# A change to a kernel

A Trainium2 kernel in Tile for eight cores. Each change is traced through the code before it is run; then its result is given, and at the end why.

## The inputs

From the reference program:

~~~python
D_MODEL = 1024
BATCH = 1
SEQ = 1024
DEPTH = 1
DEC_BATCH = 1
DEC_SEQ = 1024
PAST_LEN = 128
GRID_W = 64
N_ATTN_HEADS = 8
ATTN_HEAD_DIM = 64
D_ATTN = N_ATTN_HEADS * ATTN_HEAD_DIM
WIN_ROWS_MAX = 8
WIN_COLS = 16
D_SSD = D_MODEL
SSD_HEAD_DIM = 64
N_SSD_HEADS = D_SSD // SSD_HEAD_DIM
SSD_GROUPS = 2
SSD_HEADS_PER_GROUP = N_SSD_HEADS // SSD_GROUPS
SSD_STATE = 128
SSD_CONV_W = 5
SSD_CHUNK = 128
D_XBC = D_SSD + 2 * SSD_GROUPS * SSD_STATE
DT_MIN = 1e-3
DT_MAX = 1e-1
D_MIX = D_ATTN + D_SSD
D_IN = 3 * D_ATTN + D_SSD + D_XBC + 2 * N_SSD_HEADS
D_FF = 2816
FFN_CONV_W = 3
EPS = 1e-6
kernel_name = 'hybrid_natten_ssd_encoder'
_drawn_inputs = setup_float32
def setup_float32(seed: int = 0) -> dict:
    key = jax.random.key(0)
    ks = jax.random.split(key, 24)
    f32 = jnp.float32
    def nrm(k, shape, scale):
        return jax.random.normal(k, shape, f32) * scale
    def gain(k, shape):
        return 1.0 + 0.05 * jax.random.normal(k, shape, f32)
    dt0 = jnp.exp(jax.random.uniform(ks[12], (DEPTH, 2, N_SSD_HEADS), f32, math.log(DT_MIN), math.log(DT_MAX)))
    return {
        'x_prompt': nrm(ks[0], (BATCH, SEQ, D_MODEL), 1.0),
        'x_sample': nrm(ks[1], (DEC_BATCH, DEC_SEQ, D_MODEL), 1.0),
        'norm_mix_pre': gain(ks[2], (DEPTH, D_MODEL)),
        'norm_mix_post': gain(ks[3], (DEPTH, D_MODEL)),
        'w_in': nrm(ks[4], (DEPTH, D_MODEL, D_IN), D_MODEL ** -0.5),
        'attn_rpb': nrm(ks[5], (DEPTH, N_ATTN_HEADS, 2 * WIN_ROWS_MAX - 1, 2 * WIN_COLS - 1), 0.02),
        'attn_out_norm': gain(ks[6], (DEPTH, D_ATTN)),
        'ssd_conv_w': nrm(ks[7], (DEPTH, SSD_CONV_W, D_XBC), SSD_CONV_W ** -0.5),
        'ssd_conv_b': nrm(ks[8], (DEPTH, D_XBC), 0.02),
        'ssd_dt_bias': dt0 + jnp.log(-jnp.expm1(-dt0)),
        'ssd_a_log': jnp.log(jax.random.uniform(ks[9], (DEPTH, 2, N_SSD_HEADS), f32, 1.0, 16.0)),
        'ssd_d': gain(ks[10], (DEPTH, N_SSD_HEADS)),
        'ssd_norm': gain(ks[11], (DEPTH, D_SSD)),
        'w_out': nrm(ks[13], (DEPTH, D_MIX, D_MODEL), D_MIX ** -0.5),
        'norm_ffn_pre': gain(ks[14], (DEPTH, D_MODEL)),
        'norm_ffn_post': gain(ks[15], (DEPTH, D_MODEL)),
        'w_gate': nrm(ks[16], (DEPTH, D_MODEL, D_FF), D_MODEL ** -0.5),
        'w_up': nrm(ks[17], (DEPTH, D_MODEL, D_FF), D_MODEL ** -0.5),
        'ffn_conv_w': nrm(ks[18], (DEPTH, FFN_CONV_W, D_FF), FFN_CONV_W ** -0.5),
        'ffn_conv_b': nrm(ks[19], (DEPTH, D_FF), 0.02),
        'w_down': nrm(ks[20], (DEPTH, D_FF, D_MODEL), D_FF ** -0.5),
    }
def setup_float32(seed=0):
    import zlib
    import numpy as np
    out = dict(_drawn_inputs(seed))
    spreads = {}
    factors = {'attn_rpb': 6.246, 'ssd_d': 3.333, 'ffn_conv_b': 5.063, 'ssd_conv_b': 3.192}
    for name, (base, spread) in spreads.items():
        noise = np.random.default_rng([zlib.crc32(name.encode()), seed]).standard_normal(out[name].shape)
        drawn = base * np.exp(spread * noise) if base else spread * noise
        out[name] = __import__('jax').numpy.asarray(drawn.astype(out[name].dtype))
    for name, factor in factors.items():
        out[name] = (out[name] * factor).astype(out[name].dtype)
    return out
def setup_inputs():
    return {k: jnp.asarray(v).astype(jnp.bfloat16) for k, v in setup_float32(0).items()}
~~~

## The kernel

This version passes the check below.

~~~python
import numpy as np
import ml_dtypes
import concourse.bass as bass
from concourse import mybir
from concourse.kernels.custom_comms.operand import DstId, remote_transfer
from concourse.kernels.custom_comms.subchip_allgather import plan
from concourse.libnrt import PhysicalAddress, get_dma_mask_from_physical, logical_to_physical_core_id
BF = mybir.dt.bfloat16
F32 = mybir.dt.float32
AF = mybir.ActivationFunctionType
ALU = mybir.AluOpType
AX = mybir.AxisListType
SYNC = mybir.DependencyInfo(mybir.DependencyClass.Sync, mybir.DependencyReason.DATA)
NOSYNC = mybir.DependencyInfo(mybir.DependencyClass.NoSync, mybir.DependencyReason.DATA)
EPS = 1e-6
SEQ = 1024
DM = 1024
DFF = 2816
NF = DFF // 128
NEG = -30000.0
C_Q, C_K, C_V, C_DT, C_X, C_Z = 0, 128, 256, 384, 392, 776
NW = 1032
def input_shard_spec():
    return {}
def _const_bf():
    p = np.arange(128)
    q = p % 64
    start = np.clip(q - 8, 0, 48)
    kc = np.arange(64)
    inside = (kc[None, :] >= start[:, None]) & (kc[None, :] < start[:, None] + 16)
    cmask = np.where(inside, 0.0, NEG).astype(np.float32)
    return cmask.astype(ml_dtypes.bfloat16)
def _const_f32():
    p = np.arange(128)
    tu = (p[:, None] <= p[None, :]).astype(np.float32)
    tl = (p[:, None] >= p[None, :]).astype(np.float32)
    ones = np.ones((128, 128), np.float32)
    k = np.arange(128)
    m24 = ((k[:, None] < 24) & (k[:, None] % 8 == np.arange(8)[None, :])).astype(np.float32)
    half = np.full((128, 1), -0.5, np.float32)
    return np.concatenate([tu, tl, ones, m24, half], axis=1)
def _const_rows():
    out = np.zeros((96, 8, 1024), np.float32)
    for k in range(24):
        out[k, k % 8, :] = -1.0
    pair = (np.arange(1024) % 128) // 2
    for i in range(64):
        out[24 + i, 0:4, :] = np.where(pair < i, NEG, 0.0)
        out[24 + i, 4:8, :] = np.where(pair > i, NEG, 0.0)
    return out.astype(ml_dtypes.bfloat16)
def _const_l():
    out = np.zeros((128, 1024), np.float32)
    out[0:24] = 1.0
    pair = (np.arange(1024) % 128) // 2
    for i in range(64):
        out[56 + i] = pair == i
    return out.astype(ml_dtypes.bfloat16)
def _const_edge():
    m = np.ones((8, 4), np.float32)
    m[0, 0] = m[0, 2] = 0.0
    m[7, 1] = m[7, 3] = 0.0
    return m
def kernel(tc, ins, outs):
    nc = tc.nc
    V, S, G, T = nc.vector, nc.scalar, nc.gpsimd, nc.tensor
    groups = [list(range(8))]
    pid = nc.partition_id()
    quarter = pid % 4
    grp = quarter // 2
    par = pid % 2
    cbf_d = nc.inline_tensor(_const_bf(), name="cbf")
    cf_d = nc.inline_tensor(_const_f32(), name="cf32")
    crow_d = nc.inline_tensor(_const_rows(), name="crow")
    lrow_d = nc.inline_tensor(_const_l(), name="lrow")
    cedge_d = nc.inline_tensor(_const_edge(), name="cedge")
    toep_d = nc.dram_tensor("toep", [64, 30 * 127], BF)
    def w2(name):
        return ins[name][0]
    def chain(prev, cur):
        if prev is not None:
            tc.add_manual_dep(cur.ins, prev.ins.name, NOSYNC, reason="bank order")
        return cur
    with (
        tc.tile_pool(name="persist", bufs=1) as pp,
        tc.tile_pool(name="psum", bufs=2, space=bass.MemoryType.PSUM) as psp,
    ):
        def ps(tag, shape, dt=F32):
            return psp.tile(shape, dt, name="ps_" + tag, tag=tag)
        def exchange(dst, src, **how):
            with tc.collective(replica_groups=groups, shared_outs=[dst], sems=1) as cc:
                inc = cc.remote_dma_broadcast_einops(dst, src, remote_sem=cc.sems[0], **how)
                cc.wait_inc(cc.sems[0], inc, acquire=[dst])
        ident = pp.tile([128, 128], BF, name="ident")[:]
        avg5 = pp.tile([128, 128], BF, name="avg5")[:]
        avg10 = pp.tile([128, 128], BF, name="avg10")[:]
        cmask = pp.tile([128, 64], BF, name="cmask")[:]
        cf = pp.tile([128, 393], F32, name="cf_s")
        tu, tl, onesf, m24 = cf[:, 0:128], cf[:, 128:256], cf[:, 256:384], cf[:, 384:392]
        wout = pp.tile([128, 12, 1024], BF, name="wout", tag="wo")
        vecs = pp.tile([128, 64], F32, name="vecs")
        gb = pp.tile([128, 16], BF, name="gb")
        vecf = pp.tile([128, 88], F32, name="vecf")
        gpost = pp.tile([128, 1024], BF, name="gpost")
        xT = pp.tile([128, 8, 2, 130], BF, name="xT")
        RA = pp.tile([128, 8, 130], BF, name="RA")
        RS = pp.tile([128, 8, 260], BF, name="RS")
        MS = pp.tile([128, 8, 2, 130], BF, name="MS")
        sqa = pp.tile([128, 2, 4, 130], BF, name="sqa")
        epst = pp.tile([128, 1], F32, name="epst")
        nhalf = pp.tile([128, 1], F32, name="nhalf")
        V.memset(nhalf[:], -0.5)
        V.memset(epst[:], EPS)
        poolX = tc.tile_pool(name="xbuf", bufs=1, side="right")
        px = poolX.__enter__()
        poolA = tc.tile_pool(name="mixA", bufs=1, side="right")
        pa = poolA.__enter__()
        poolB = tc.tile_pool(name="mixB", bufs=1)
        pb = poolB.__enter__()
        xs_t = px.tile([128, 8, 1024], BF, name="xs_t", tag="xs")
        W = pa.tile([128, 8, NW], BF, name="W")
        hT = pa.tile([128, 8, 1024], BF, name="hT")
        raw = pa.tile([128, 3, 1028], BF, name="raw")
        rows0 = pb.tile([8, 128], BF, name="rows0")
        def vec_rows(name):
            return ins[name][0].rearrange("(r p) -> r p", p=128)
        G.dma_start(out=rows0[:], in_=vec_rows("norm_mix_pre"))
        win = w2("w_in").rearrange("(k p) c -> p k c", p=128)
        G.dma_start(out=W[:, :, 0:128], in_=win[:, :, bass.ds(quarter * 128, 128)])
        G.memset(ident, 1.0)
        G.affine_select(out=ident, in_=ident, pattern=[[1, 128]], compare_op=ALU.is_equal, fill=0.0,
                        base=0, channel_multiplier=-1)
        S.preload_act_table_set("natural_log_exp_and_others")
        V.memset(avg5, 1.0 / 512)
        V.memset(avg10, 1.0 / DM)
        def load_w(c0, n, off):
            nc.sync.dma_start(out=W[:, :, c0:c0 + n], in_=win[:, :, off])
        with tc.If(pid < 4) as cmp:
            for t in range(8):
                nc.sync.dma_start(out=xs_t[:, t, :], in_=ins["x_prompt"][0, t * 128:(t + 1) * 128, :])
        with cmp.Else():
            for t in range(8):
                nc.sync.dma_start(out=xs_t[:, t, :], in_=ins["x_sample"][0, t * 128:(t + 1) * 128, :])
        load_w(C_K, 128, bass.ds(quarter * 128 + 512, 128))
        load_w(C_V, 128, bass.ds(quarter * 128 + 1024, 128))
        load_w(C_DT, 4, bass.ds(quarter * 4 + 4096, 4))
        load_w(C_DT + 4, 4, bass.ds(quarter * 4 + 4112, 4))
        dtp_raw = pb.tile([128, 2, 2, 4], BF, name="dtp_raw")
        nc.sync.dma_start(out=dtp_raw[:, 0], in_=w2("ssd_dt_bias")[:, bass.ds(quarter * 4, 4)].partition_broadcast(128))
        nc.sync.dma_start(out=dtp_raw[:, 1], in_=w2("ssd_a_log")[:, bass.ds(quarter * 4, 4)].partition_broadcast(128))
        nc.sync.dma_start(out=cf[:], in_=cf_d[:, :])
        load_w(C_X + 256, 128, bass.ds(grp * 128 + par * 256 + 3584, 128))
        load_w(C_X, 256, bass.ds(quarter * 256 + 2560, 256))
        rows2 = pb.tile([88, 128], BF, name="rows2")
        rpbs = pb.tile([30, 127], BF, name="rpbs")
        V.memset(rpbs[:], 0.0)
        G.dma_start(out=rpbs[:, 48:79], in_=w2("attn_rpb").rearrange("h a b -> (h a) b")[bass.ds(quarter * 30, 30), :])
        G.dma_start(out=cmask, in_=cbf_d[:, :])
        G.dma_start(out=toep_d[:, :].rearrange("q (r c) -> r q c", r=30),
                    in_=rpbs[:].unsqueeze(1).to_broadcast([30, 64, 127]))
        rows1 = pb.tile([64, 128], BF, name="rows1")
        V.memset(rows1[:], 0.0)
        def rowload(dst, r0, n, src):
            G.dma_start(out=dst[r0:r0 + n, :], in_=src)
        cwv, cbv = w2("ssd_conv_w"), ins["ssd_conv_b"][0]
        offs = [quarter * 256, quarter * 256 + 128, grp * 128 + par * 256 + 1024]
        for i, o in enumerate(offs):
            rowload(rows1, 8 + 5 * i, 5, cwv[:, bass.ds(o, 128)])
            rowload(rows1, 28 + i, 1, cbv[bass.ds(o, 128)].unsqueeze(0))
        rowload(rows1, 32, 4, vec_rows("attn_out_norm"))
        rowload(rows1, 36, 8, vec_rows("ssd_norm"))
        rowload(rows1, 44, 8, vec_rows("norm_mix_post"))
        rowload(rows1, 52, 8, vec_rows("norm_ffn_pre"))
        bias = pb.tile([128, 15, 64], BF, name="bias")
        for h in range(2):
            src = bass.AP(toep_d, 63 + h * 15 * 127, [[30 * 127 - 1, 64], [127, 15], [1, 64]])
            G.dma_start(out=bias[64 * h:64 * h + 64, :, :], in_=src)
        load_w(C_Z, 256, bass.ds(quarter * 256 + 1536, 256))
        dsk = pb.tile([128, 2], BF, name="dsk")
        dvec = ins["ssd_d"][0]
        for h in range(2):
            src = dvec[bass.ds(quarter * 4, 4)].rearrange("(a b) -> b a", b=2)[h:h + 1, :]
            nc.sync.dma_start(out=dsk[64 * h:64 * h + 64, :], in_=src.partition_broadcast(64).squeeze(1))
        L = pb.tile([128, 1024], BF, name="L")
        qblk_t = pp.tile([128, 2, 8, 130], BF, name="qblk", tag="sq")
        qblk = qblk_t[:].rearrange("p a b c -> p (a b c)")[:, 0:2048].rearrange("p (r q) -> p r q", r=16)
        xtp = pb.tile([128, 8, 2, 384], BF, name="xtp")
        MA = pb.tile([128, 8, 130], BF, name="MA")
        V.memset(qblk, 0.0)
        for c in range(3):
            G.memset(raw[:, c, 0:2], 0.0)
            G.memset(raw[:, c, 1026:1028], 0.0)
        G.memset(xtp[:], 0.0)
        for t in (MA, MS):
            G.memset(t[:], 0.0)
        xres = pb.tile([128, 2, 1024], BF, name="xres")
        xh = pb.tile([4, 1024], BF, name="xh")
        edge = pb.tile([4, 1], F32, name="edge")
        fcw = w2("ffn_conv_w").rearrange("t (f p) -> t f p", p=128)
        for t in range(3):
            rowload(rows2, 22 * t, 22, fcw[t])
        rowload(rows2, 66, 22, vec_rows("ffn_conv_b"))
        g8 = pb.tile([128, 8], F32, name="g8")
        pg8 = ps("o", [128, 8], BF)
        ss = pb.tile([128, 8], F32, name="ss")
        zs = pb.tile([128, 2, 1024], BF, name="zs")
        rstd = pb.tile([128, 8], F32, name="rstd")
        def scale_w(c0, c1, after=None):
            for k in range(8):
                chain(after, V.tensor_scalar(out=W[:, k, c0:c1], in0=W[:, k, c0:c1], scalar1=g8[:, k:k + 1], scalar2=None, op0=ALU.mult))
        copies, lastt = [], [None]
        def front(t):
            xn = xs_t[:, t, :]
            if t not in (1, 3):
                S.activation(out=zs[:, 0, :], in_=xn, func=AF.Square, scale=1.0 / 32, accum_out=ss[:, t:t + 1])
            else:
                V.scalar_tensor_tensor(out=zs[:, 1, :], in0=xn, scalar=1.0 / DM, in1=xn, op0=ALU.mult, op1=ALU.mult,
                                       accum_out=ss[:, t:t + 1])
            S.activation(out=ss[:, t:t + 1], in_=ss[:, t:t + 1], func=AF.Ln, bias=epst[:])
            S.activation(out=rstd[:, t:t + 1], in_=ss[:, t:t + 1], func=AF.Exp, scale=-0.5)
            chain(copies[t - 2] if t >= 2 else None,
                  V.tensor_scalar(out=xn, in0=xn, scalar1=rstd[:, t:t + 1], scalar2=None, op0=ALU.mult))
            pt = ps("tp", [128, 8, 128], BF)
            for k in range(8):
                lastt[0] = T.transpose(out=pt[:, k, :], in_=xn[:, k * 128:(k + 1) * 128], identity=ident)
            copies.append(V.tensor_copy(out=hT[:, :, t * 128:(t + 1) * 128], in_=pt[:]))
            return copies[-1]
        last_mm = [None]
        def proj(c0, half, after=None):
            p = ps("pj", [128, 512])
            for k in range(8):
                last_mm[0] = T.matmul(out=p[:], lhsT=W[:, k, c0:c0 + 128], rhs=hT[:, k, half * 512:(half + 1) * 512],
                         start=(k == 0), stop=(k == 7))
                chain(after if k == 0 else None, last_mm[0])
            return p
        kT = pb.tile([128, 1024], BF, name="kT")
        VE = pb.tile([128, 8, 128], BF, name="VE")
        VO = pb.tile([128, 7, 128], BF, name="VO")
        dx = pb.tile([128, 8, 8], F32, name="dx")
        dtb = pb.tile([128, 8], F32, name="dtb")
        av = pb.tile([128, 8], F32, name="av")
        def b8(ap, n=8):
            return ap.unsqueeze(1).to_broadcast([128, n, 8])
        def vproj(t0, n):
            p = ps("pj", [128, 3, 136])
            prev = None
            for t in range(n):
                for k in range(8):
                    tok = (t0 + t) * 128
                    prev = chain(prev, T.matmul(out=p[:, t, :], lhsT=hT[:, k, tok:tok + 128],
                                                rhs=W[:, k, C_V:C_V + 136], start=(k == 0), stop=(k == 7)))
            S.activation(out=VE[:, t0:t0 + n, :], in_=p[:, 0:n, 0:128], func=AF.Copy)
            V.tensor_tensor(out=dx[:, t0:t0 + n, :], in0=p[:, 0:n, 128:136], in1=b8(dtb[:], n), op=ALU.add)
            return prev
        def qproj(hf):
            p = proj(C_Q, hf)
            for h in range(2):
                r = slice(64 * h, 64 * h + 64)
                c = S.activation(out=qblk[r, hf * 8:hf * 8 + 8, 64 * h:64 * h + 64],
                                 in_=p[r, :].rearrange("p (r q) -> p r q", q=64), func=AF.Copy, scale=0.125)
            return c
        def kproj(hf):
            p = proj(C_K, hf)
            V.tensor_copy(out=kT[:, hf * 512:(hf + 1) * 512], in_=p[:])
        for t in range(4):
            done = front(t)
        chain(lastt[0], T.transpose(out=pg8[:], in_=rows0[:], identity=ident[0:8, 0:8]))
        chain(done, V.tensor_copy(out=g8[:], in_=pg8[:]))
        scale_w(C_Q, C_K, done)
        qproj(0)
        for t in range(4, 8):
            done = front(t)
        scale_w(C_K, C_V, done)
        qcopy = qproj(1)
        kproj(0)
        scale_w(C_V, C_X, done)
        kproj(1)
        lastq = last_mm[0]
        Rr = px.tile([128, 8, 1024], BF, name="Rr", tag="xs")
        nc.sync.dma_start(out=L[:], in_=lrow_d[:, :])
        nc.sync.dma_start(out=Rr[32:128, :, :], in_=crow_d[:, :, :])
        pv = ps("o", [128, 64], BF)
        chain(lastq, T.transpose(out=pv[:], in_=rows1[:], identity=ident[0:64, 0:64]))
        V.tensor_copy(out=vecs[:], in_=pv[:])
        V.tensor_scalar(out=vecs[:, 8:32], in0=vecs[:, 8:32], scalar1=0.5, scalar2=None, op0=ALU.mult)
        dskf = pb.tile([128, 2], F32, name="dskf")
        chain(done, V.tensor_copy(out=dskf[:], in_=dsk[:]))
        dgD = pb.tile([128, 2, 128], BF, name="dgD")
        for i in range(2):
            V.tensor_scalar(out=dgD[:, i, :], in0=ident, scalar1=dskf[:, i:i + 1], scalar2=None, op0=ALU.mult)
        chain(done, V.tensor_tensor(out=bias[:], in0=bias[:], in1=cmask.unsqueeze(1).to_broadcast([128, 15, 64]), op=ALU.add))
        chain(done, V.tensor_copy(out=dtb[:], in_=dtp_raw[:, 0].rearrange("p a b -> p (a b)")))
        vproj(0, 3)
        vproj(3, 3)
        scale_w(C_X + 256, C_X + 384, done)
        scale_w(C_X, C_X + 256, done)
        scale_w(C_Z, NW, done)
        chain(qcopy, S.activation(out=av[:], in_=dtp_raw[:, 1].rearrange("p a b -> p (a b)"), func=AF.Exp))
        V.tensor_scalar(out=av[:], in0=av[:], scalar1=-1.0, scalar2=None, op0=ALU.mult)
        lastv = vproj(6, 2)
        nc.sync.dma_start(out=VO[0:64, :, :], in_=VE[64:128, 0:7, :])
        vo = nc.sync.dma_start(out=VO[64:128, :, :], in_=VE[0:64, 1:8, :])
        dl = pb.tile([128, 8, 8], F32, name="dl")
        dt = pb.tile([128, 8, 8], F32, name="dt")
        da = pb.tile([128, 8, 8], F32, name="da")
        ldt = pb.tile([128, 8, 8], F32, name="ldt")
        V.tensor_scalar(out=dl[:], in0=dx[:], scalar1=40.0, scalar2=None, op0=ALU.min)
        S.activation(out=dl[:], in_=dl[:], func=AF.Exp)
        S.activation(out=dl[:], in_=dl[:], func=AF.Ln, bias=1.0)
        V.tensor_tensor(out=dt[:], in0=dx[:], in1=dl[:], op=ALU.max)
        V.tensor_scalar(out=ldt[:], in0=dt[:], scalar1=1e-30, scalar2=None, op0=ALU.max)
        S.activation(out=ldt[:], in_=ldt[:], func=AF.Ln)
        V.tensor_tensor(out=da[:], in0=dt[:], in1=b8(av[:]), op=ALU.mult)
        V.tensor_scalar(out=da[:], in0=da[:], scalar1=-70.0, scalar2=None, op0=ALU.max)
        gps = ps("o", [128, 3, 64])
        daf = da[:].rearrange("p c k -> p (c k)")
        prev = None
        for i, m in enumerate((tu, tl, onesf)):
            prev = chain(prev, T.matmul(out=gps[:, i, :], lhsT=m, rhs=daf, start=True, stop=True))
        Gt = pb.tile([128, 8, 8], F32, name="Gt")
        Gs = pb.tile([128, 8, 8], F32, name="Gs")
        tot = pb.tile([128, 8, 8], F32, name="tot")
        gv = gps[:].rearrange("p i (c k) -> p i c k", c=8)
        V.tensor_copy(out=Gt[:, :, 0:4], in_=gv[:, 0, :, 0:4])
        V.tensor_copy(out=Gt[:, :, 4:8], in_=gv[:, 1, :, 4:8])
        V.tensor_copy(out=tot[:], in_=gv[:, 2])
        sp = pb.tile([128, 8, 56], BF, name="sp")
        rem = pb.tile([128, 8, 8], F32, name="rem")
        V.tensor_tensor(out=Gs[:], in0=Gt[:], in1=ldt[:], op=ALU.subtract)
        G.memset(sp[:], 0.0)
        for src, o in ((Gt, 0), (Gs, 32)):
            V.tensor_copy(out=sp[:, :, o:o + 8], in_=src[:])
            V.tensor_tensor(out=rem[:], in0=src[:], in1=sp[:, :, o:o + 8], op=ALU.subtract)
            V.tensor_copy(out=sp[:, :, o + 8:o + 16], in_=rem[:])
            V.tensor_tensor(out=sp[:, :, o + 16:o + 24], in0=rem[:], in1=sp[:, :, o + 8:o + 16], op=ALU.subtract)
        pr = ps("o", [56, 1024], BF)
        for c in range(8):
            T.transpose(out=pr[:, c * 128:(c + 1) * 128], in_=sp[:, c, :], identity=ident)
        arow = pb.tile([32, 1024], BF, name="arow")
        V.tensor_copy(out=arow[:], in_=pr[0:32, :])
        S.activation(out=L[32:56, :], in_=pr[32:56, :], func=AF.Copy)
        for b in range(8):
            V.tensor_scalar(out=Rr[0:32, b, :], in0=arow[:], scalar1=m24[0:32, b:b + 1], scalar2=None, op0=ALU.mult)
        Q2 = pb.tile([128, 8, 8], F32, name="Q2")
        Q3 = pb.tile([128, 8, 8], F32, name="Q3")
        Qt = pb.tile([128, 8, 8], F32, name="Qt")
        V.tensor_tensor(out=Q2[:], in0=tot[:], in1=Gt[:], op=ALU.subtract)
        S.activation(out=Q2[:], in_=Q2[:], func=AF.Exp)
        V.tensor_tensor(out=Q2[:], in0=Q2[:], in1=dt[:], op=ALU.mult)
        S.activation(out=Q3[:], in_=Gt[:], func=AF.Exp)
        S.activation(out=Qt[:], in_=tot[:], func=AF.Exp)
        exps, attl = [], []
        def attention(r2):
            O = ps("o", [128, 2, 128])
            prev = None
            for rr in range(2):
                r = r2 * 2 + rr
                rs = min(max(r - 4, 0), 8)
                ro = rs - r + 7
                sc = ps("sc", [128, 512])
                T.matmul(out=sc[:], lhsT=ident, rhs=bias[:, ro:ro + 8, :], start=True, stop=False)
                T.matmul(out=sc[:], lhsT=qblk[:, r, :], rhs=kT[:, rs * 64:rs * 64 + 512], start=False, stop=True)
                mx = pb.tile([128, 1], F32, name="mx", bufs=4)
                sm = pb.tile([128, 1], F32, name="sm", bufs=4)
                P = pb.tile([128, 512], BF, name="P", bufs=3)
                V.reduce_max(out=mx[:], in_=sc[:], axis=AX.X, negate=True)
                exps.append(S.activation(out=P[:], in_=sc[:], func=AF.Exp, bias=mx[:], accum_out=sm[:]))
                V.reciprocal(out=sm[:], in_=sm[:])
                V.tensor_scalar(out=P[:], in0=P[:], scalar1=sm[:], scalar2=None, op0=ALU.mult)
                ptp = ps("tp", [128, 4, 128], BF)
                for i in range(4):
                    T.transpose(out=ptp[:, i, :], in_=P[:, i * 128:(i + 1) * 128], identity=ident)
                PT = pb.tile([128, 4, 128], BF, name="PT", bufs=3)
                if rr == 0:
                    V.tensor_copy(out=PT[:], in_=ptp[:])
                else:
                    S.activation(out=PT[:], in_=ptp[:], func=AF.Copy)
                for i in range(4):
                    vt = VE[:, rs // 2 + i, :] if rs % 2 == 0 else VO[:, (rs - 1) // 2 + i, :]
                    prev = chain(prev, T.matmul(out=O[:, rr, :], lhsT=vt, rhs=PT[:, i, :],
                                                start=(i == 0), stop=(i == 3)))
            attl.append(prev)
            S.activation(out=MA[0:64, r2, 1:129].rearrange("p (a q) -> p a q", a=2), in_=O[0:64, :, 0:64], func=AF.Copy)
            V.tensor_copy(out=MA[64:128, r2, 1:129].rearrange("p (a q) -> p a q", a=2), in_=O[64:128, :, 64:128])
        xbc = pb.tile([128, 2, 1024], BF, name="xbc")
        own = pa.tile([128, 1024], BF, name="own")
        BC = pb.tile([128, 2, 1024], BF, name="BC")
        convd = [xbc[:, 0, :], xbc[:, 1, :], own[:]]
        tanhs = []
        def conv(c):
            dg = pb.tile([128, 5, 128], BF, name="dg%d" % c)
            for t in range(5):
                (G if c == 1 else V).tensor_scalar(out=dg[:, t, :], in0=ident, scalar1=vecs[:, 8 + 5 * c + t:9 + 5 * c + t],
                                scalar2=None, op0=ALU.mult)
            for hf in range(2):
                p = proj(C_X + 128 * c, hf)
                V.tensor_copy(out=raw[:, c, 2 + hf * 512:2 + (hf + 1) * 512], in_=p[:])
            for hf in range(2):
                p = ps("pj", [128, 512])
                for t in range(5):
                    T.matmul(out=p[:], lhsT=dg[:, t, :], rhs=raw[:, c, hf * 512 + t:hf * 512 + t + 512],
                             start=(t == 0), stop=(t == 4))
                u = pb.tile([128, 512], BF, name="u", bufs=2)
                th = pb.tile([128, 512], BF, name="th", bufs=2)
                S.activation(out=u[:], in_=p[:], func=AF.Identity, bias=vecs[:, 28 + c:29 + c])
                tanhs.append(S.activation(out=th[:], in_=p[:], func=AF.Tanh, bias=vecs[:, 28 + c:29 + c]))
                V.scalar_tensor_tensor(out=convd[c][:, hf * 512:(hf + 1) * 512], in0=th[:], scalar=1.0, in1=u[:],
                                       op0=ALU.add, op1=ALU.mult)
        def zgate(c, afters):
            for hf in range(2):
                p = proj(C_Z + 128 * c, hf, afters[hf])
                th = pb.tile([128, 512], BF, name="th", bufs=2)
                tanhs.append(S.activation(out=th[:], in_=p[:], func=AF.Tanh, scale=0.5))
                V.scalar_tensor_tensor(out=zs[:, c, hf * 512:(hf + 1) * 512], in0=th[:], scalar=1.0, in1=p[:],
                                       op0=ALU.add, op1=ALU.mult)
        def pair_exchange():
            with tc.collective(replica_groups=groups, shared_outs=[BC[:]], sems=2) as cc:
                passed = cc.remote_sem_update_broadcast(cc.sems[1]).ins
                for arm in tc.SwitchCoreId([mybir.EngineType.Pool], n=128):
                    me = plan(2, arm.node_id_4 & 1)[arm.pa.phys]
                    sends = []
                    for w in me.writes:
                        pa_ = PhysicalAddress.from_phys(w.dst)
                        sends.append(remote_transfer(dst_ids=[DstId(rid=pa_.rid, pnc=pa_.pnc)], dma_engine_mask=w.engines,
                                                     remote_sem=cc.sems[0].sem, src=own[:], dst=BC[:, me.rank, :]))
                    cc.remote_dma_fused(sends)
                cc.wait_inc(cc.sems[0], 16, acquire=[BC[:]])
                cc.wait_inc(cc.sems[1], passed.remote_sem_inc(), acquire=[BC[:]])
        btok = pb.tile([128, 8, 128], BF, name="btok")
        xtv = xtp[:].rearrange("p c a (h x) -> p c a h x", h=2)
        def bc(ap):
            return ap.unsqueeze(2).to_broadcast([128, 4, 64])
        def tokmajor(c):
            tk = slice(c * 128, (c + 1) * 128)
            p = ps("tp", [128, 3, 128], BF)
            for i in range(3):
                T.transpose(out=p[:, i, :], in_=(xbc[:, i, tk] if i < 2 else BC[:, 0, tk]), identity=ident)
            V.tensor_copy(out=xtv[:, c, :, :, 0:64], in_=p[:, 0:2, :].rearrange("p a (h e) -> p a h e", h=2))
            return S.activation(out=btok[:, c, :], in_=p[:, 2, :], func=AF.Copy)
        Gms = []
        def fold(k, eng, after):
            if eng is S:
                f = S.activation(out=wout[:, k, :], in_=wout[:, k, :], func=AF.Copy, scale=vecs[:, 32 + k:33 + k])
            else:
                f = eng.tensor_scalar(out=wout[:, k, :], in0=wout[:, k, :], scalar1=vecs[:, 32 + k:33 + k], scalar2=None,
                                      op0=ALU.mult)
            chain(after, f)
        def ssd_e(c):
            tk = slice(c * 128, (c + 1) * 128)
            E = pb.tile([128, 2, 4, 128], BF, name="E", bufs=2)
            for d in range(2):
                p = ps("sc", [128, 4, 128])
                T.matmul(out=p[:], lhsT=L[:, tk], rhs=Rr[:, 4 * d:4 * d + 4, tk], start=True, stop=True)
                S.activation(out=E[:, d], in_=p[:], func=AF.Exp)
                sg = 1 - 2 * d
                lastaff[0] = G.affine_select(out=E[:, d], in_=E[:, d], pattern=[[0, 4], [sg, 128]], compare_op=ALU.is_ge, fill=0.0,
                                base=0, channel_multiplier=-sg)
            Gm = pb.tile([128, 4, 128], BF, name="Gm", bufs=8)
            (G if c < 4 else V).tensor_tensor(out=Gm[:], in0=E[:, 0], in1=E[:, 1], op=ALU.add)
            Gms.append(Gm)
        def ssd_cb(c4):
            p = ps("sc", [128, 4, 128])
            prev = None
            for i in range(4):
                c = c4 * 4 + i
                tk = slice(c * 128, (c + 1) * 128)
                prev = chain(prev, T.matmul(out=p[:, i, :], lhsT=BC[:, 0, tk], rhs=BC[:, 1, tk], start=True, stop=True))
            CB = pb.tile([128, 4, 128], BF, name="CB", bufs=2)
            S.activation(out=CB[:], in_=p[:], func=AF.Copy)
            for i in range(4):
                Gm = Gms[c4 * 4 + i]
                V.tensor_tensor(out=Gm[:], in0=Gm[:], in1=CB[:, i, :].unsqueeze(1).to_broadcast([128, 4, 128]), op=ALU.mult)
        S_in = pb.tile([128, 8, 2, 256], BF, name="S_in")
        G.memset(S_in[:, 0, 0, :], 0.0)
        G.memset(S_in[:, 7, 1, :], 0.0)
        last = [None, None]
        lastxq = [None]
        lastaff = [None]
        def ssd_state(i):
            for d in range(2):
                c = i if d == 0 else 7 - i
                xq = pb.tile([128, 256], BF, name="xq%d" % d, bufs=2)
                lastxq[0] = G.tensor_tensor(out=xq[:].rearrange("p (a h e) -> p a h e", a=2, h=2), in0=xtv[:, c, :, :, 0:64],
                                in1=Q2[:, c, 4 * d:4 * d + 4].rearrange("p (a h) -> p a h", a=2).unsqueeze(3).to_broadcast([128, 2, 2, 64]),
                                op=ALU.mult)
                sp_ = ps("o", [128, 256])
                T.matmul(out=sp_[:], lhsT=btok[:, c, :], rhs=xq[:], start=True, stop=(i == 0))
                if i > 0:
                    dec = pb.tile([128, 256], BF, name="dec%d" % d, bufs=2)
                    V.tensor_tensor(out=dec[:].rearrange("p (h e) -> p h e", h=4), in0=last[d].rearrange("p (h e) -> p h e", h=4),
                                    in1=bc(Qt[:, c, 4 * d:4 * d + 4]), op=ALU.mult)
                    T.matmul(out=sp_[:], lhsT=ident, rhs=dec[:], start=False, stop=True)
                cn = i + 1 if d == 0 else 6 - i
                S.activation(out=S_in[:, cn, d, :], in_=sp_[:], func=AF.Copy)
                last[d] = S_in[:, cn, d, :]
        def ssd_chunk(c, after=None, after2=None):
            tk = slice(c * 128, (c + 1) * 128)
            Gm = Gms[c]
            po = ps("tp", [128, 8, 64])
            T.matmul(out=po[:], lhsT=BC[:, 1, tk], rhs=S_in[:, c].rearrange("p d e -> p (d e)"), start=True, stop=True)
            yo = pb.tile([128, 8, 64], BF, name="yo", bufs=2)
            chain(after, V.tensor_tensor(out=yo[:], in0=po[:], in1=Q3[:, c, :].unsqueeze(2).to_broadcast([128, 8, 64]), op=ALU.mult))
            yp = ps("sc", [128, 2, 128])
            prev = None
            for a in range(2):
                prev = chain(prev, T.matmul(out=yp[:, a, :], lhsT=dgD[:, a, :], rhs=xbc[:, a, tk], start=True, stop=False))
                for h in range(2):
                    prev = chain(prev, T.matmul(out=yp[:, a, :], lhsT=xtp[:, c, a, 128 * h:128 * h + 128], rhs=Gm[:, 2 * a + h, :],
                                                start=False, stop=False))
                for d in range(2):
                    prev = chain(prev, T.matmul(out=yp[:, a, :], lhsT=yo[:, 4 * d + 2 * a:4 * d + 2 * a + 2, :].rearrange("p a b -> p (a b)"),
                                                rhs=ident, start=False, stop=(d == 1)))
            return chain(after2, V.scalar_tensor_tensor(out=MS[:, c, :, 1:129], in0=yp[:], scalar=0.5, in1=zs[:, :, tk],
                                                        op0=ALU.mult, op1=ALU.mult))
        wov = w2("w_out").rearrange("(k p) c -> p k c", p=128)
        for i in range(3):
            vo = chain(vo, nc.sync.dma_start(out=wout[:, 4 * i:4 * i + 4, :], in_=wov[:, 4 * i:4 * i + 4, :]))
        fold(0, G, None)
        conv(2)
        pair_exchange()
        fold(1, G, None)
        attention(0)
        fold(2, S, None)
        fold(4, V, None)
        fold(5, V, None)
        ssd_e(0)
        conv(0)
        fold(6, V, None)
        fold(7, V, None)
        attention(1)
        fold(3, S, None)
        fold(8, V, None)
        fold(9, V, None)
        ssd_e(1)
        ssd_e(2)
        conv(1)
        fold(10, V, None)
        attention(2)
        fold(11, V, None)
        ssd_e(3)
        ssd_e(4)
        for i in range(4):
            tokmajor(i)
            bt = tokmajor(7 - i)
        vo = chain(vo, nc.sync.dma_start(out=gpost[:], in_=ins["norm_ffn_post"][0].partition_broadcast(128)))
        tc.add_manual_dep(vo.ins, bt.ins.name, SYNC, reason="queue order")
        chain(vo, nc.sync.dma_start(out=edge[:], in_=cedge_d[bass.ds(pid, 1), :].rearrange("a b -> b a")))
        for s, n in enumerate(("x_prompt", "x_sample")):
            chain(vo, nc.sync.dma_start(out=xres[:, s, :], in_=ins[n][0, bass.ds(pid * 128, 128), :]))
            chain(vo, nc.sync.dma_start(out=xh[2 * s:2 * s + 1, :], in_=ins[n][0, bass.ds((pid * 128 + 1023) % 1024, 1), :]))
            chain(vo, nc.sync.dma_start(out=xh[2 * s + 1:2 * s + 2, :], in_=ins[n][0, bass.ds((pid * 128 + 128) % 1024, 1), :]))
        ssd_state(0)
        ssd_state(1)
        attention(3)
        ssd_e(5)
        ssd_state(2)
        ssd_state(3)
        attention(4)
        ssd_e(6)
        ssd_state(4)
        ssd_state(5)
        attention(5)
        ssd_e(7)
        ssd_state(6)
        zgate(0, attl[2:4])
        ssd_cb(0)
        attention(6)
        ssd_cb(1)
        zgate(1, attl[4:6])
        attention(7)
        V.tensor_copy(out=MA[:, 0:7, 129:130], in_=MA[:, 1:8, 1:2])
        mac = V.tensor_copy(out=MA[:, 1:8, 0:1], in_=MA[:, 0:7, 128:129])
        exchange(RA[:], MA[:], rearrange="R P S F -> S P R F")
        pre = S.preload_act_table_set("abs_reciprocal_sqrt_and_small")
        for t in exps[-4:] + tanhs:
            chain(t, pre)
        poolA.__exit__(None, None, None)
        poolC = tc.tile_pool(name="wgp", bufs=1, side="right")
        pc = poolC.__enter__()
        wg = pc.tile([128, 8, DFF], BF, name="wg")
        wgv = w2("w_gate").rearrange("(k p) c -> p k c", p=128)
        def load_wg(i0, i1, after=None):
            for i in range(i0, i1):
                sl = slice(i * 352, (i + 1) * 352)
                d = nc.sync.dma_start(out=wg[:, :, sl], in_=wgv[:, :, sl])
                if after is not None:
                    tc.add_manual_dep(d.ins, after.ins.name, SYNC, reason="queue order")
        load_wg(0, 3)
        lastr = [None]
        def rstd_of(p, n):
            w = p.shape[1] if len(p.shape) == 2 else p.shape[1] * p.shape[2]
            rb = pp.tile([128, 260], BF, name="rb", bufs=3)
            lastr[0] = S.activation(out=rb[:, 0:n], in_=p, func=AF.Abs_reciprocal_sqrt, bias=epst[:])
            return rb[:, 0:n]
        NA = RA[:].rearrange("p (s j) t -> p s j t", s=2)
        def ra_norm():
            sqi = V.tensor_tensor(out=sqa[:].rearrange("p s j t -> p (s j) t"), in0=RA[:], in1=RA[:], op=ALU.mult)
            pst = ps("o", [128, 2, 130])
            prev = None
            for s in range(2):
                for j in range(4):
                    prev = chain(prev, T.matmul(out=pst[:, s, :], lhsT=avg5, rhs=sqa[:, s, j, :], start=(j == 0), stop=(j == 3)))
            ra = rstd_of(pst[:].rearrange("p s t -> p (s t)"), 260)
            for s in range(2):
                nai = V.tensor_tensor(out=NA[:, s], in0=RA[:, 4 * s:4 * s + 4, :],
                                in1=ra[:, s * 130:s * 130 + 130].unsqueeze(1).to_broadcast([128, 4, 130]), op=ALU.mult)
            return sqi, nai
        sqi = nai = None
        for c in (3, 4, 2, 5, 1, 6, 0, 7):
            msw = ssd_chunk(c, sqi if c == 0 else None, nai if c == 7 else None)
            if c == 4:
                load_wg(3, 5, msw)
            if c == 6:
                sqi, nai = ra_norm()
        pv2 = ps("o", [128, 88], BF)
        T.transpose(out=pv2[:], in_=rows2[:], identity=ident[0:88, 0:88])
        V.tensor_copy(out=vecf[:], in_=pv2[:])
        V.tensor_copy(out=MS[:, 0:7, :, 129:130], in_=MS[:, 1:8, :, 1:2])
        V.tensor_copy(out=MS[:, 1:8, :, 0:1], in_=MS[:, 0:7, :, 128:129])
        exchange(RS[:], MS[:].rearrange("p s a t -> p s (a t)"), rearrange="R P S F -> S P R F")
        chain(mac, V.tensor_scalar(out=xh[:], in0=xh[:], scalar1=edge[:], scalar2=None, op0=ALU.mult))
        for s in range(2):
            p = ps("tp", [128, 8, 128], BF)
            for k in range(8):
                T.transpose(out=p[:, k, :], in_=xres[:, s, k * 128:(k + 1) * 128], identity=ident)
            xtc = S.activation(out=xT[:, :, s, 1:129], in_=p[:], func=AF.Copy)
        p = ps("tp", [128, 8, 4], BF)
        for k in range(8):
            T.transpose(out=p[:, k, :], in_=xh[:, k * 128:(k + 1) * 128], identity=ident[0:4, 0:4])
        for s in range(2):
            V.tensor_copy(out=xT[:, :, s, 0:130:129], in_=p[:, :, 2 * s:2 * s + 2])
        V.tensor_copy(out=gb[:], in_=vecs[:, 44:60])
        poolB.__exit__(None, None, None)
        poolD = tc.tile_pool(name="ffn", bufs=1)
        pd = poolD.__enter__()
        wu = pd.tile([128, 8, DFF], BF, name="wu")
        wd0 = pd.tile([128, 11, 1024], BF, name="wd0")
        wuv = w2("w_up").rearrange("(k p) c -> p k c", p=128)
        for i in range(8):
            sl = slice(i * 352, (i + 1) * 352)
            if i >= 3:
                load_wg(i + 2, i + 3, xtc) if i < 6 else None
            d = nc.sync.dma_start(out=wu[:, :, sl], in_=wuv[:, :, sl])
            tc.add_manual_dep(d.ins, xtc.ins.name, SYNC, reason="queue order")
        wdv = w2("w_down").rearrange("(f p) c -> p f c", p=128)
        nc.sync.dma_start(out=wd0[:], in_=wdv[:, 0:11, :])
        RSf = RS[:].rearrange("p (s j) (a t) -> p s (j a) t", j=4, a=2)
        NS = RSf
        sqs = pp.tile([128, 2, 8, 130], BF, name="sqs", tag="sq")
        mtag = (("pj", "pj", "o"), ("sc", "sc", "tp"))
        mb = [[ps(mtag[s][b], [128, 3, 130]) for b in range(3)] for s in range(2)]
        pe_last = [None]
        def mm(**kw):
            pe_last[0] = chain(pe_last[0], T.matmul(**kw))
        def wo_part(s, k0, terms, m0=0, m1=8):
            for m in range(m0, m1):
                for i, t in enumerate(terms):
                    k = k0 + i
                    mm(out=mb[s][m // 3][:, m % 3, :], lhsT=wout[:, k, m * 128:(m + 1) * 128], rhs=t,
                       start=(k == 0 and m % 3 == 0), stop=(k == 11 and m in (2, 5, 7)))
        wo_part(0, 0, [NA[:, 0, j, :] for j in range(4)])
        V.tensor_tensor(out=sqs[:, 0], in0=RSf[:, 0], in1=RSf[:, 0], op=ALU.mult)
        S.activation(out=sqs[:, 1], in_=RSf[:, 1], func=AF.Square)
        mo = pd.tile([128, 2, 8, 130], BF, name="mo")
        x2 = pd.tile([128, 2, 8, 130], BF, name="x2")
        h2 = pd.tile([128, 8, 2, 130], BF, name="h2")
        sq1 = pp.tile([128, 2, 8, 130], BF, name="sq1", tag="sq")
        def ssd_norm(s):
            pst = ps("o", [128, 2, 130])
            for g in range(2):
                for j in range(4):
                    mm(out=pst[:, g, :], lhsT=avg5, rhs=sqs[:, s, 4 * g + j, :], start=(j == 0), stop=(j == 3))
            rg = rstd_of(pst[:].rearrange("p g t -> p (g t)"), 260)
            V.tensor_tensor(out=NS[:, s].rearrange("p (g j) t -> p g j t", g=2), in0=RSf[:, s].rearrange("p (g j) t -> p g j t", g=2),
                            in1=rg.rearrange("p (g t) -> p g t", g=2).unsqueeze(2).to_broadcast([128, 2, 4, 130]), op=ALU.mult)
        def evac(s, after=None):
            for b in range(3):
                n = min(3, 8 - 3 * b)
                ms = slice(3 * b, 3 * b + n)
                ev = V.tensor_tensor(out=mo[:, s, ms, :], in0=mb[s][b][:, 0:n, :],
                                     in1=gb[:, ms].unsqueeze(2).to_broadcast([128, n, 130]), op=ALU.mult)
                chain(after if b else None, ev)
                S.activation(out=sq1[:, s, ms, :], in_=mb[s][b][:, 0:n, :], func=AF.Square)
        def feat_rstd(src):
            p = ps("o", [128, 130])
            for m in range(8):
                mm(out=p[:], lhsT=avg10, rhs=src[:, m, :], start=(m == 0), stop=(m == 7))
            return rstd_of(p[:], 130)
        def b8_(ap):
            return ap.unsqueeze(1).to_broadcast([128, 8, 130])
        def resid(s, r1):
            V.tensor_tensor(out=mo[:, s], in0=mo[:, s], in1=b8_(r1), op=ALU.mult)
            V.tensor_tensor(out=x2[:, s], in0=mo[:, s], in1=xT[:, :, s, :], op=ALU.add)
            for k in range(8):
                if k % 3 != 2:
                    g_ = V.tensor_scalar(out=mo[:, s, k, :], in0=x2[:, s, k, :], scalar1=vecs[:, 52 + k:53 + k], scalar2=None, op0=ALU.mult)
                else:
                    S.activation(out=mo[:, s, k, :], in_=x2[:, s, k, :], func=AF.Copy, scale=vecs[:, 52 + k:53 + k])
            S.activation(out=sq1[:, s, 4:8], in_=x2[:, s, 4:8], func=AF.Square)
            V.tensor_tensor(out=sq1[:, s, 0:4], in0=x2[:, s, 0:4], in1=x2[:, s, 0:4], op=ALU.mult)
            return g_
        def norm2(s):
            r2s[s] = feat_rstd(sq1[:, s])
            V.tensor_tensor(out=h2[:, :, s, :], in0=mo[:, s], in1=b8_(r2s[s]), op=ALU.mult)
        late = px.tile([128, 8192], BF, name="late", tag="xs")
        aT = late[:, 0:NF * 256].rearrange("p (f s t) -> p f s t", f=NF, s=2)
        x2t = late[:, NF * 256:NF * 256 + 2048].rearrange("p (s d) -> p s d", s=2)
        def ffn_mm(f, pg, pu, s):
            cs = slice(f * 128, (f + 1) * 128)
            hg = mo[:, s] if s is not None else h2[:].rearrange("p k s t -> p k (s t)")
            hu = mo[:, s, :, 1:129] if s is not None else h2[:, :, :, 1:129]
            return ([(pg, wg[:, k, cs], hg[:, k], k) for k in range(8)] + [(pu, wu[:, k, cs], hu[:, k], k) for k in range(8)])
        def taps(f, c1, c2, pgv, n):
            S.activation(out=c1, in_=pgv[..., 0:n], func=AF.Identity, scale=vecf[:, f:f + 1], bias=vecf[:, 66 + f:67 + f])
            V.scalar_tensor_tensor(out=c2, in0=pgv[..., 1:n + 1], scalar=vecf[:, 22 + f:23 + f], in1=c1, op0=ALU.mult, op1=ALU.add)
            V.scalar_tensor_tensor(out=c2, in0=pgv[..., 2:n + 2], scalar=vecf[:, 44 + f:45 + f], in1=c2, op0=ALU.mult, op1=ALU.add)
        F0 = 3
        c2s = {}
        def ffn_head(s, between):
            pg = ps(("pj", "sc")[s], [128, F0, 130])
            pu = ps(("tp", "tp")[s], [128, F0, 128])
            c1 = pd.tile([128, F0, 128], F32, name="c1h")
            c2 = pd.tile([128, F0, 128], F32, name="c2h", bufs=2)
            pgs = pd.tile([128, F0, 130], F32, name="pgs")
            for f in range(F0):
                for p, w, h, k in ffn_mm(f, pg[:, f, :], pu[:, f, :], s):
                    mm(out=p, lhsT=w, rhs=h, start=(k == 0), stop=(k == 7))
                if f in between:
                    between[f]()
            V.tensor_tensor(out=pgs[:], in0=pg[:], in1=r2s[s].unsqueeze(1).to_broadcast([128, F0, 130]), op=ALU.mult)
            for f in range(F0):
                taps(f, c1[:, f, :], c2[:, f, :], pgs[:, f, :], 128)
            c2s[s] = (c2, pu)
        def ffn_head2(s):
            c2, pu = c2s[s]
            ge = pd.tile([128, F0, 128], BF, name="geh")
            chain(lastr[0], S.activation(out=ge[:], in_=c2[:], func=AF.Gelu_apprx_tanh))
            V.tensor_tensor(out=ge[:], in0=ge[:], in1=r2s[s][:, 1:129].unsqueeze(1).to_broadcast([128, F0, 128]), op=ALU.mult)
            V.tensor_tensor(out=aT[:, 0:F0, s, :], in0=ge[:], in1=pu[:], op=ALU.mult)
        r2s = {}
        att = [NA[:, 1, j, :] for j in range(4)]
        ssd = [[NS[:, s, i, :] for i in range(8)] for s in range(2)]
        wo_part(1, 0, att, 0, 3)
        ssd_norm(0)
        wo_part(1, 0, att, 3, 6)
        ssd_norm(1)
        wo_part(1, 0, att, 6, 8)
        wo_part(0, 4, ssd[0])
        evac(0)
        wo_part(1, 4, ssd[1], 0, 4)
        scaled = resid(0, feat_rstd(sq1[:, 0]))
        wo_part(1, 4, ssd[1], 4, 8)
        evac(1, scaled)
        ffn_head(0, {0: lambda: resid(1, feat_rstd(sq1[:, 1])), 1: lambda: norm2(0)})
        ffn_head(1, {0: lambda: norm2(1)})
        ffn_head2(0)
        ffn_head2(1)
        wd1 = pp.tile([128, 11, 1024], BF, name="wd1", tag="wo")
        wds = (wd0, wd1)
        nc.sync.dma_start(out=wd1[:], in_=wdv[:, 11:22, :])
        lastg = None
        for f in range(F0, NF):
            pg = ps(("pj", "sc")[f % 2], [128, 2, 130])
            pu = ps(("tp", "o")[f % 2], [128, 2, 128])
            for p, w, h, k in ffn_mm(f, pg[:].rearrange("p s t -> p (s t)"), pu[:], None):
                T.matmul(out=p, lhsT=w, rhs=h, start=(k == 0), stop=(k == 7))
            c1 = pd.tile([128, 2, 128], F32, name="c1", bufs=2)
            c2 = pd.tile([128, 2, 128], F32, name="c2", bufs=2)
            ge = pd.tile([128, 2, 128], BF, name="ge", bufs=2)
            taps(f, c1[:], c2[:], pg[:], 128)
            lastg = S.activation(out=ge[:], in_=c2[:], func=AF.Gelu_apprx_tanh)
            V.tensor_tensor(out=aT[:, f], in0=ge[:], in1=pu[:], op=ALU.mult)
            if f == F0 + 2:
                for s in range(2):
                    p = ps("o", [128, 8, 128], BF)
                    for k in range(8):
                        T.transpose(out=p[:, k, :], in_=x2[:, s, k, 1:129], identity=ident)
                    V.tensor_copy(out=x2t[:, s, :], in_=p[:].rearrange("p a b -> p (a b)"))
        chain(lastg, S.preload_act_table_set("abs_reciprocal_sqrt_and_small"))
        ot = pp.tile([128, 2, 8, 130], BF, name="ot", tag="sq")
        ot = ot[:].rearrange("p a b c -> p (a b c)")[:, 0:2048].rearrange("p (s d) -> p s d", s=2)
        poolC.__exit__(None, None, None)
        poolE = tc.tile_pool(name="outp", bufs=1, side="right")
        pe = poolE.__enter__()
        parts = [(0, 0, 512), (0, 512, 1024), (1, 0, 256), (1, 256, 512), (1, 512, 768), (1, 768, 1024)]
        got = [[pe.tile([128, 4, b_ - a_], BF, name="got%d%d" % (i, g)) for g in range(2)] for i, (_, a_, b_) in enumerate(parts)]
        with tc.collective(replica_groups=groups, shared_outs=[t_[:] for g_ in got for t_ in g_], sems=2 * len(parts)) as cc:
            for s in range(2):
                po = [ps("pj", [128, 512]), ps("sc", [128, 256]), ps("o", [128, 256])]
                acc = pd.tile([128, 3], F32, name="acc", bufs=2)
                bi = pd.tile([128, 2], F32, name="bi", bufs=2)
                rs_ = pd.tile([128, 1], F32, name="rs_", bufs=2)
                fos = pe.tile([128, 1024], BF, name="fos%d" % s)
                jk = pd.tile([128, 512], BF, name="jk", bufs=1)
                for i, cs in enumerate((slice(0, 512), slice(512, 768), slice(768, 1024))):
                    for f in range(NF):
                        T.matmul(out=po[i][:], lhsT=aT[:, f, s, :], rhs=wds[f // 11][:, f % 11, cs],
                                 start=(f == 0), stop=(f == NF - 1))
                    S.activation(out=jk[:, 0:cs.stop - cs.start], in_=po[i][:], func=AF.Square, scale=1.0 / 32, accum_out=acc[:, i:i + 1])
                    V.tensor_tensor(out=fos[:, cs], in0=po[i][:], in1=gpost[:, cs], op=ALU.mult)
                    if i < 2:
                        V.tensor_scalar(out=bi[:, i:i + 1], in0=acc[:, i:i + 1], scalar1=(EPS if i == 0 else bi[:, 0:1]),
                                        scalar2=None, op0=ALU.add)
                S.activation(out=rs_[:], in_=acc[:, 2:3], func=AF.Abs_reciprocal_sqrt, bias=bi[:, 1:2])
                for s_, a_, b_ in parts:
                    if s_ == s:
                        V.scalar_tensor_tensor(out=ot[:, s, a_:b_], in0=fos[:, a_:b_], scalar=rs_[:], in1=x2t[:, s, a_:b_],
                                               op0=ALU.mult, op1=ALU.add)
            for arm in tc.SwitchCoreId([mybir.EngineType.Pool], n=512):
                rank = arm.logical % 8
                phys = [logical_to_physical_core_id(arm.logical - rank + r, arm.node_id_4 & 1, trn_type="TRN2") for r in range(8)]
                masks = [get_dma_mask_from_physical(p_, phys[0]) for p_ in phys]
                to_first = PhysicalAddress.from_phys(phys[0])
                for i, (s, a_, b_) in enumerate(parts):
                    cc.remote_dma(got[i][rank // 4][:, rank % 4, :], ot[:, s, a_:b_], remote_sem=cc.sems[2 * i + rank // 4], pid=to_first.pnc, routing_id=to_first.rid,
                                  dma_engine_mask=masks[rank])
                if rank == 0:
                    for i in range(len(parts)):
                        for g in range(2):
                            cc.wait_inc(cc.sems[2 * i + g], sum(bin(m_).count("1") for m_ in masks[4 * g:4 * g + 4]), acquire=[got[i][g][:]])
            with tc.If(pid == 0):
                for i, g in [(i, g) for i in range(len(parts)) for g in range(2)]:
                    s, a_, b_ = parts[i]
                    nc.sync.dma_start(out=outs[s][0].rearrange("(r p) d -> p r d", p=128)[:, 4 * g:4 * g + 4, a_:b_], in_=got[i][g][:])
        poolE.__exit__(None, None, None)
        poolX.__exit__(None, None, None)
        poolD.__exit__(None, None, None)
~~~

## The check

Each version is built for the chip and then run in the instruction-level simulator with its race detector on. The run must end, and the outputs must be finite and agree with the reference within bounds. A version can fail by a data race, a semaphore race, a deadlock, NaN or inf, wrong values, a read of memory that it has not written, or a refusal by the build. The simulator fills memory that was never written with NaN and refuses most reads of bytes that still belong to an earlier tile. Tile gives a tile its slot at its first write; tiles of one tag take their slots in the order in which the code first writes them, while other ready work may be reordered; a deadlock over slots is found when the kernel is built.

## Change 1, to the kernel above

~~~diff
--- before.py
+++ after.py
@@ -498,7 +498,7 @@
             po = ps("tp", [128, 8, 64])
             T.matmul(out=po[:], lhsT=BC[:, 1, tk], rhs=S_in[:, c].rearrange("p d e -> p (d e)"), start=True, stop=True)
             yo = pb.tile([128, 8, 64], BF, name="yo", bufs=2)
-            chain(after, V.tensor_tensor(out=yo[:], in0=po[:], in1=Q3[:, c, :].unsqueeze(2).to_broadcast([128, 8, 64]), op=ALU.mult))
+            chain(after, (G if c in (4, 5, 6) else V).tensor_tensor(out=yo[:], in0=po[:], in1=Q3[:, c, :].unsqueeze(2).to_broadcast([128, 8, 64]), op=ALU.mult))
             yp = ps("sc", [128, 2, 128])
             prev = None
             for a in range(2):
~~~

### Trace

1. The diff has one hunk, in `ssd_chunk`. The multiply that writes `yo` moves from `V` to `G` when `c in (4, 5, 6)`, and stays on `V` for the other five chunks. Buffers touched: `po` (tag "tp", pool `psp`, shape [128, 8, 64] F32), `yo` (SBUF, BF, bufs=2) and `Q3` (SBUF, F32). No shape, tag, index or semaphore is edited.

2. Where does `po` live? `po = ps("tp", [128, 8, 64])` calls `psp.tile(shape, dt, ...)`, and `psp` is opened with `space=bass.MemoryType.PSUM`. Its size is 8 * 64 * 4 = 2048 bytes per partition, exactly one PSUM bank. Its writer is `T.matmul(out=po[:], lhsT=BC[:, 1, tk], ...)`, which can write only PSUM. So `in0=po[:]` is a PSUM operand.

3. Which calls take the new engine? The loop is `for c in (3, 4, 2, 5, 1, 6, 0, 7)`. First trip c=3: the conditional gives `V`. Second trip c=4: it gives `G`, where `G` is `nc.gpsimd` from `V, S, G, T = nc.vector, nc.scalar, nc.gpsimd, nc.tensor`. Fourth trip c=5 and sixth trip c=6 also give `G`. Last trip c=7 gives `V`. These are Python conditionals on a Python integer, so three GpSimd `tensor_tensor` instructions are certainly emitted, on every core.

4. Is a GpSimd read of `po` legal? The Trainium skill, on its PSUM page, states that GpSimd can neither read nor write PSUM, and that a GpSimd instruction with a PSUM operand fails the compiler back end's verifier. The instruction for c=4 has `in0=po[:]` in PSUM. The engine is named explicitly, through `G`, and not through an engine-agnostic call, so nothing in the line permits a reroute to VectorE. No copy to SBUF stands between the matmul and this read. The operand is illegal for the engine.

5. Do other GpSimd `tensor_tensor` or `tensor_scalar` calls in the kernel read PSUM, which would contradict step 4? `fold(0, G, None)` reads `wout` and `vecs`, both SBUF. `conv(1)` on `G` reads `ident` and `vecs`, SBUF. The `Gm` sum on `G` for c < 4 reads `E`, SBUF. `lastxq[0] = G.tensor_tensor(...)` reads `xtv` and `Q2`, SBUF. `G.affine_select` works on `E`, SBUF. All PSUM evacuations go through `V` or `S`. The moved instruction is the only GpSimd access to PSUM.

6. The other operands: `Q3[:, c, :].unsqueeze(2).to_broadcast([128, 8, 64])` is F32 in SBUF, written by `S.activation(out=Q3[:], in_=Gt[:], func=AF.Exp)` well before. The output `yo` is bf16 in SBUF. The same broadcast style appears in the `xq` multiply on `G`, so shape and dtype raise no separate question.

7. Would ordering have suffered? `after` is non-None only for c == 0, where the call passes `sqi`; that chunk stays on `V`. For c = 4, 5, 6 `chain(None, ...)` returns the instruction without adding an edge. Tile derives the semaphores for matmul to `yo` and for `yo` to the later matmuls from tile accesses, whichever engine is named. The slots of `yo` (two) and of "tp" (two) are released after their readers, and the order of first writes is unchanged: c=3, 4, 2 and so on. No deadlock or race arises from the move in the printed lines.

8. Timing against the neighbours: on the Pool queue the last work before this is from `ssd_state(6)`, the exchange of `MA` and the like. None of it reads the `yo` of c=4, so no cycle over the queue appears.

9. Weighing: the one finding is the PSUM operand on a GpSimd instruction, for c = 4, 5 and 6. It does not depend on schedule or data, and it would be met when the instruction is made or verified, before any simulation. No other fault competes with it. The forecast is that the build refuses the kernel at the `tensor_tensor` of chunk 4, the first of the three to be traced.

Verdict before the run: the build refuses it (chance of passing: 2 in 100).

### Result

The version was refused by the build.

~~~text
ValueError: I-1603 (InstTensorTensor): ins[0], tensor 'ps_tp_1600', is in PSUM, which the Pool engine (nc.gpsimd) cannot read or write, and the compiler refuses it. Issue this instruction on nc.vector or nc.scalar, or give it a tensor in SBUF
~~~

## Trying a fix

Step 4 found this fault. `ins[0]` is `in0=po[:]`, the tag "tp" PSUM tile named `ps_tp_1600` in the message, on the Pool engine. A repair must supply an SBUF operand; staging through `yo` needs no new tile. No other printed `G` call reads PSUM.

~~~diff
--- before.py
+++ after.py
@@ -499,5 +499,7 @@
             T.matmul(out=po[:], lhsT=BC[:, 1, tk], rhs=S_in[:, c].rearrange("p d e -> p (d e)"), start=True, stop=True)
             yo = pb.tile([128, 8, 64], BF, name="yo", bufs=2)
-            chain(after, (G if c in (4, 5, 6) else V).tensor_tensor(out=yo[:], in0=po[:], in1=Q3[:, c, :].unsqueeze(2).to_broadcast([128, 8, 64]), op=ALU.mult))
+            if c in (4, 5, 6):
+                S.activation(out=yo[:], in_=po[:], func=AF.Copy)
+            chain(after, (G if c in (4, 5, 6) else V).tensor_tensor(out=yo[:], in0=(yo if c in (4, 5, 6) else po)[:], in1=Q3[:, c, :].unsqueeze(2).to_broadcast([128, 8, 64]), op=ALU.mult))
             yp = ps("sc", [128, 2, 128])
             prev = None
~~~

ScalarE evacuates `po` into `yo`, and GpSimd scales `yo` in place, as `fold(0, G, None)` does with `wout`. Space and slot counts stay the same, and Tile orders copy, multiply and matmuls through `yo`. The new risks are one extra bf16 rounding in three chunks, and a changed schedule near the activation table switch. Copy is filler in every set, and `yo` was bf16 already, so both risks look small. Chance of passing: 88 in 100.

The patched version passed the check.

The run confirms that the staged version builds, agrees with the reference and shows no race or deadlock; it was not run on a chip. The patch cures the fault: ScalarE reads PSUM, and `G` still does the multiply for chunks 4, 5 and 6. It gives up evacuating `po` in one instruction and adds one bf16 rounding in those chunks. The printed lines show no other place to mend. An SBUF operand is needed only if the multiply is to stay on `G`: the message also allows `nc.vector` or `nc.scalar`, and putting all eight multiplies on `V` would take the change back.

## Why change 1 failed

The rule comes from the message and the Trainium skill's PSUM page: GpSimd can neither read nor write PSUM. The line chooses the engine by name, so nothing may reroute it. Before the change all eight chunks issued this multiply on `V`, which may read PSUM. The message does not name the chunk; chunk 4, the first sent to `G`, is likely.

On a chip. The build refuses this version, so no program exists and nothing reaches a chip.

The trace in hindsight. The forecast was right. Step 4 decided it, on the facts that steps 2 and 3 set down, and these hold.

The refusal by itself did not test step 7's claim about slots and ordering or step 8's about the Pool queue. The patched version ran with the three multiplies on `G`, behind a ScalarE copy, and showed no race or deadlock. That agrees with both steps, though for a slightly different program: there the "tp" slot waits for the copy, not for the multiply. No second fault showed.

To carry over. When an instruction is moved to `nc.gpsimd`, trace each operand back to the pool that allocates it, and check that none lies in PSUM, which that engine cannot read or write.
